# Decode attention: splitting the paged key and value loads over two issuing engines

A Trainium2 kernel in raw Bass, reviewed for correctness before it was run.

## The reference

~~~python
import jax, jax.numpy as jnp
from jax import lax
import numpy as np
D_MODEL = 1024
BATCH = 1
SEQ = 512
DEPTH = 1
DEC_BATCH = 8
DEC_SEQ = 4
PAST_LEN = 4096
PAGE_SIZE = 128
SB_HEADS = 8
SB_HEAD_DIM = 64
SB_WIDTH = SB_HEADS * SB_HEAD_DIM
Q_BLOCK = 128
SB_BIAS_START = -2.0
RET_HEADS = 4
RET_QK_DIM = 128
RET_V_DIM = 256
RET_QK_WIDTH = RET_HEADS * RET_QK_DIM
RET_V_WIDTH = RET_HEADS * RET_V_DIM
RET_CHUNK = 128
ROPE_BASE = 10000.0
PEER_HEADS = 8
PEER_HALF = 128
PEER_QUERY_DIM = 2 * PEER_HALF
N_KEYS = 128
N_EXPERTS = N_KEYS * N_KEYS
PEER_TOPK = 16
PLE_DIM = 256
RMS_EPS = 1e-6
PROJ_SIZES = (SB_WIDTH, SB_WIDTH, SB_WIDTH, RET_QK_WIDTH, RET_QK_WIDTH, RET_V_WIDTH, RET_V_WIDTH, D_MODEL, D_MODEL)
PROJ_SPLITS = tuple(int(s) for s in np.cumsum(PROJ_SIZES)[:-1])
PROJ_WIDTH = int(sum(PROJ_SIZES))
kernel_name = "stickbreak_retention_peer_hybrid_step"
F32 = jnp.float32
def rms_norm(x, g):
    xf = x.astype(F32)
    y = xf * lax.rsqrt(jnp.mean(xf * xf, axis=-1, keepdims=True) + RMS_EPS)
    return (y * g.astype(F32)).astype(x.dtype)
def rotary(x, pos):
    half = x.shape[-1] // 2
    inv = ROPE_BASE ** (-jnp.arange(half, dtype=F32) / half)
    ang = pos.astype(F32)[:, None] * inv[None, :]
    cos = jnp.cos(ang)[None, :, None, :]
    sin = jnp.sin(ang)[None, :, None, :]
    xf = x.astype(F32)
    x1, x2 = xf[..., :half], xf[..., half:]
    return jnp.concatenate([x1 * cos - x2 * sin, x1 * sin + x2 * cos], axis=-1).astype(x.dtype)
def ret_log_gamma():
    return jnp.log1p(-jnp.exp2(-5.0 - jnp.arange(RET_HEADS, dtype=F32)))
def mixer_inputs(x, pos, norm_g, w_in, q_g, k_g):
    B, T, _ = x.shape
    h = rms_norm(x, norm_g)
    proj = h @ w_in
    qa, ka, va, qb, kb, vb, gb, ga_pre, gb_pre = jnp.split(proj, PROJ_SPLITS, axis=-1)
    qa = rms_norm(qa.reshape(B, T, SB_HEADS, SB_HEAD_DIM), q_g)
    ka = rms_norm(ka.reshape(B, T, SB_HEADS, SB_HEAD_DIM), k_g)
    va = va.reshape(B, T, SB_HEADS, SB_HEAD_DIM)
    qb = rotary(qb.reshape(B, T, RET_HEADS, RET_QK_DIM), pos)
    kb = rotary(kb.reshape(B, T, RET_HEADS, RET_QK_DIM), pos) * (RET_QK_DIM ** -0.5)
    vb = vb.reshape(B, T, RET_HEADS, RET_V_DIM)
    return qa, ka, va, qb, kb, vb, gb, ga_pre, gb_pre
def sb_attend(q, k, v, q_pos, k_pos, bias):
    z = jnp.einsum('bqhd,bkhd->bhqk', q.astype(F32), k.astype(F32)) * (q.shape[-1] ** -0.5)
    z = z + bias.astype(F32)[None, :, None, None]
    mask = k_pos[None, :] < q_pos[:, None]
    log_not = jnp.where(mask, jax.nn.log_sigmoid(-z), 0.0)
    suffix = lax.cumsum(log_not, axis=3, reverse=True) - log_not
    a = jnp.where(mask, jnp.exp(jax.nn.log_sigmoid(z) + suffix), 0.0)
    return jnp.einsum('bhqk,bkhd->bqhd', a, v.astype(F32))
def sb_prompt(q, k, v, bias):
    B, S, H, D = q.shape
    nb = S // Q_BLOCK
    qb = q.reshape(B, nb, Q_BLOCK, H, D).transpose(1, 0, 2, 3, 4)
    posb = jnp.arange(S).reshape(nb, Q_BLOCK)
    k_pos = jnp.arange(S)
    out = lax.map(lambda a: sb_attend(a[0], k, v, a[1], k_pos, bias), (qb, posb))
    return out.transpose(1, 0, 2, 3, 4).reshape(B, S, H, D)
def retention_chunk(state, q, k, v):
    C = q.shape[1]
    lg = ret_log_gamma()
    idx = jnp.arange(C, dtype=F32)
    diff = idx[:, None] - idx[None, :]
    causal = diff >= 0
    decay = jnp.where(causal[None], jnp.exp(jnp.where(causal, diff, 0.0)[None] * lg[:, None, None]), 0.0)
    qf, kf, vf = q.astype(F32), k.astype(F32), v.astype(F32)
    scores = jnp.einsum('bihd,bjhd->bhij', qf, kf) * decay[None]
    inner = jnp.einsum('bhij,bjhe->bihe', scores, vf)
    q_decay = jnp.exp((idx[:, None] + 1.0) * lg[None, :])
    cross = jnp.einsum('bihd,bhde->bihe', qf, state) * q_decay[None, :, :, None]
    k_decay = jnp.exp((C - 1.0 - idx)[:, None] * lg[None, :])
    new_state = jnp.exp(C * lg)[None, :, None, None] * state + jnp.einsum('bjhd,bjhe->bhde', kf * k_decay[None, :, :, None], vf)
    return new_state, inner + cross
def retention_prompt(q, k, v):
    B, S, H, DK = q.shape
    nc = S // RET_CHUNK
    to_chunks = lambda t: t.reshape(B, nc, RET_CHUNK, H, t.shape[-1]).transpose(1, 0, 2, 3, 4)
    init = jnp.zeros((B, H, DK, v.shape[-1]), F32)
    final, outs = lax.scan(lambda s, xs: retention_chunk(s, *xs), init, (to_chunks(q), to_chunks(k), to_chunks(v)))
    return final, outs.transpose(1, 0, 2, 3, 4).reshape(B, S, H, v.shape[-1])
def peer_block(h, w_q, sub_keys, u_tab, v_tab):
    T = h.shape[0]
    q = (h @ w_q).reshape(T, PEER_HEADS, 2, PEER_HALF)
    s = jnp.einsum('thcd,hcnd->thcn', q.astype(F32), sub_keys.astype(F32))
    s1, i1 = lax.top_k(s[:, :, 0], PEER_TOPK)
    s2, i2 = lax.top_k(s[:, :, 1], PEER_TOPK)
    cand = (s1[..., :, None] + s2[..., None, :]).reshape(T, PEER_HEADS, PEER_TOPK * PEER_TOPK)
    top, flat = lax.top_k(cand, PEER_TOPK)
    e = jnp.take_along_axis(i1, flat // PEER_TOPK, axis=-1) * N_KEYS + jnp.take_along_axis(i2, flat % PEER_TOPK, axis=-1)
    g = jax.nn.softmax(top, axis=-1)
    u = u_tab[e]
    act = jax.nn.gelu(jnp.einsum('thkd,td->thk', u, h).astype(F32))
    return jnp.einsum('thk,thkd->td', (g * act).astype(h.dtype), v_tab[e])
def peer_apply(h, block, w_q, sub_keys, u_tab, v_tab):
    B, T, D = h.shape
    hb = h.reshape(-1, block, D)
    out = lax.map(lambda t: peer_block(t, w_q, sub_keys, u_tab, v_tab), hb)
    return out.reshape(B, T, D)
def merge_and_channel(x, o_a, o_b, gb, ga_pre, gb_pre, p_emb, block, ret_norm_g, w_a_up, w_b_up, w_out,
                      norm_ffn_g, peer_w_q, peer_sub_keys, peer_u, peer_v, norm_ple_g, w_ple_gate, w_ple):
    B, T, _ = x.shape
    y_a = o_a.astype(x.dtype).reshape(B, T, SB_WIDTH) @ w_a_up
    ob = rms_norm(o_b, ret_norm_g).astype(x.dtype) * jax.nn.silu(gb.reshape(B, T, RET_HEADS, RET_V_DIM))
    y_b = ob.reshape(B, T, RET_V_WIDTH) @ w_b_up
    merged = jax.nn.sigmoid(ga_pre) * y_a + jax.nn.sigmoid(gb_pre) * y_b
    x = x + merged @ w_out
    h2 = rms_norm(x, norm_ffn_g)
    x = x + peer_apply(h2, block, peer_w_q, peer_sub_keys, peer_u, peer_v)
    gate = jax.nn.sigmoid(rms_norm(x, norm_ple_g) @ w_ple_gate)
    return x + gate * (p_emb @ w_ple)
def setup_inputs(seed: int = 0) -> dict:
    key = jax.random.key(seed)
    ks = jax.random.split(key, 32)
    n_pages = PAST_LEN // PAGE_SIZE
    n_used = DEC_BATCH * n_pages
    n_phys = n_used + max(1, n_used // 4)
    nrm = lambda k, shape, scale: jax.random.normal(k, shape, F32) * scale
    gain = lambda k, shape: 1.0 + 0.02 * jax.random.normal(k, shape, F32)
    page_table = jax.random.permutation(ks[7], n_phys)[:n_used].reshape(DEC_BATCH, n_pages).astype(jnp.int32)
    sb_bias = (SB_BIAS_START - jnp.arange(SB_HEADS, dtype=F32))[None, :] + 0.1 * jax.random.normal(ks[24], (DEPTH, SB_HEADS), F32)
    return {
        "x_prompt": nrm(ks[0], (BATCH, SEQ, D_MODEL), 1.0),
        "x_sample": nrm(ks[1], (DEC_BATCH, DEC_SEQ, D_MODEL), 1.0),
        "cache_k": nrm(ks[2], (DEPTH, n_phys, PAGE_SIZE, SB_HEADS, SB_HEAD_DIM), 1.0),
        "cache_v": nrm(ks[3], (DEPTH, n_phys, PAGE_SIZE, SB_HEADS, SB_HEAD_DIM), 1.0),
        "state_ret": nrm(ks[4], (DEPTH, DEC_BATCH, RET_HEADS, RET_QK_DIM, RET_V_DIM), 0.5),
        "page_table": page_table,
        "p_prompt": nrm(ks[5], (DEPTH, BATCH, SEQ, PLE_DIM), 1.0),
        "p_sample": nrm(ks[6], (DEPTH, DEC_BATCH, DEC_SEQ, PLE_DIM), 1.0),
        "norm_mix_g": gain(ks[8], (DEPTH, D_MODEL)),
        "w_in": nrm(ks[9], (DEPTH, D_MODEL, PROJ_WIDTH), D_MODEL ** -0.5),
        "q_norm_g": gain(ks[10], (DEPTH, SB_HEAD_DIM)),
        "k_norm_g": gain(ks[11], (DEPTH, SB_HEAD_DIM)),
        "sb_bias": sb_bias,
        "ret_norm_g": gain(ks[12], (DEPTH, RET_HEADS, RET_V_DIM)),
        "w_a_up": nrm(ks[13], (DEPTH, SB_WIDTH, D_MODEL), SB_WIDTH ** -0.5),
        "w_b_up": nrm(ks[14], (DEPTH, RET_V_WIDTH, D_MODEL), RET_V_WIDTH ** -0.5),
        "w_out": nrm(ks[15], (DEPTH, D_MODEL, D_MODEL), D_MODEL ** -0.5),
        "norm_ffn_g": gain(ks[16], (DEPTH, D_MODEL)),
        "peer_w_q": nrm(ks[17], (DEPTH, D_MODEL, PEER_HEADS * PEER_QUERY_DIM), D_MODEL ** -0.5),
        "peer_sub_keys": nrm(ks[18], (DEPTH, PEER_HEADS, 2, N_KEYS, PEER_HALF), PEER_HALF ** -0.5),
        "peer_u": nrm(ks[19], (DEPTH, N_EXPERTS, D_MODEL), D_MODEL ** -0.5),
        "peer_v": nrm(ks[20], (DEPTH, N_EXPERTS, D_MODEL), PEER_HEADS ** -0.5),
        "norm_ple_g": gain(ks[21], (DEPTH, D_MODEL)),
        "w_ple_gate": nrm(ks[22], (DEPTH, D_MODEL, D_MODEL), D_MODEL ** -0.5),
        "w_ple": nrm(ks[23], (DEPTH, PLE_DIM, D_MODEL), PLE_DIM ** -0.5),
    }
def reference(x_prompt, x_sample, cache_k, cache_v, state_ret, page_table, p_prompt, p_sample,
              norm_mix_g, w_in, q_norm_g, k_norm_g, sb_bias, ret_norm_g, w_a_up, w_b_up, w_out, norm_ffn_g,
              peer_w_q, peer_sub_keys, peer_u, peer_v, norm_ple_g, w_ple_gate, w_ple):
    S = x_prompt.shape[1]
    DB, T = x_sample.shape[0], x_sample.shape[1]
    past_len = page_table.shape[1] * cache_k.shape[2]
    pos_p = jnp.arange(S)
    pos_s = past_len + jnp.arange(T)
    k_pos_s = jnp.arange(past_len + T)
    xp, xs = x_prompt, x_sample
    kp, vp, sp, kn, vn, sn = [], [], [], [], [], []
    for i in range(DEPTH):
        tail = (ret_norm_g[i], w_a_up[i], w_b_up[i], w_out[i], norm_ffn_g[i], peer_w_q[i], peer_sub_keys[i],
                peer_u[i], peer_v[i], norm_ple_g[i], w_ple_gate[i], w_ple[i])
        qa, ka, va, qb, kb, vb, gb, ga_pre, gb_pre = mixer_inputs(xp, pos_p, norm_mix_g[i], w_in[i], q_norm_g[i], k_norm_g[i])
        o_a = sb_prompt(qa, ka, va, sb_bias[i])
        st_p, o_b = retention_prompt(qb, kb, vb)
        xp = merge_and_channel(xp, o_a, o_b, gb, ga_pre, gb_pre, p_prompt[i], Q_BLOCK, *tail)
        kp.append(ka.astype(cache_k.dtype))
        vp.append(va.astype(cache_v.dtype))
        sp.append(st_p.astype(state_ret.dtype))
        qa, ka, va, qb, kb, vb, gb, ga_pre, gb_pre = mixer_inputs(xs, pos_s, norm_mix_g[i], w_in[i], q_norm_g[i], k_norm_g[i])
        k_past = cache_k[i][page_table].reshape(DB, past_len, SB_HEADS, SB_HEAD_DIM)
        v_past = cache_v[i][page_table].reshape(DB, past_len, SB_HEADS, SB_HEAD_DIM)
        k_all = jnp.concatenate([k_past, ka.astype(k_past.dtype)], axis=1)
        v_all = jnp.concatenate([v_past, va.astype(v_past.dtype)], axis=1)
        o_a = sb_attend(qa, k_all, v_all, pos_s, k_pos_s, sb_bias[i])
        st_s, o_b = retention_chunk(state_ret[i].astype(F32), qb, kb, vb)
        xs = merge_and_channel(xs, o_a, o_b, gb, ga_pre, gb_pre, p_sample[i], T, *tail)
        kn.append(ka.astype(cache_k.dtype))
        vn.append(va.astype(cache_v.dtype))
        sn.append(st_s.astype(state_ret.dtype))
    return (xp, xs, jnp.stack(kp), jnp.stack(vp), jnp.stack(sp), jnp.stack(kn), jnp.stack(vn), jnp.stack(sn))
_drawn_inputs = setup_inputs
def setup_inputs(seed=0):
    import zlib
    import numpy as np
    out = dict(_drawn_inputs(seed))
    spreads = {}
    factors = {'q_norm_g': 19.594,
     'k_norm_g': 7.474,
     'ret_norm_g': 10.69,
     'norm_ple_g': 200.0,
     'norm_ffn_g': 9.499}
    for name, (base, spread) in spreads.items():
        noise = np.random.default_rng([zlib.crc32(name.encode()), seed]).standard_normal(out[name].shape)
        drawn = base * np.exp(spread * noise) if base else spread * noise
        out[name] = __import__('jax').numpy.asarray(drawn.astype(out[name].dtype))
    for name, factor in factors.items():
        out[name] = (out[name] * factor).astype(out[name].dtype)
    return out
~~~

## The kernel before

This version passed the check below.

Parts that the change does not touch are left out, as marked.

~~~python
from contextlib import ExitStack
import concourse.bass as bass
from concourse import mybir
F32 = mybir.dt.float32
I32 = mybir.dt.int32
U32 = mybir.dt.uint32
ALU = mybir.AluOpType
ACT = mybir.ActivationFunctionType
AX = mybir.AxisListType
P = 128
D = 1024
DC = D // P
SEQ = 512
PT = SEQ // P
DECB, DECT = 8, 4
NS = DECB * DECT
TILES = PT + 1
TOK = SEQ + NS
H, HD = 8, 64
HP = H // 2
RH, RK, RV = 4, 128, 256
PAGES = 32
PEER_H, TOPK, NKEY = 8, 16, 128
PLE = 256
EPS = 1e-6
FAR = -1.0e30
GONE = -3.0e38
GELU_A, GELU_C = 0.044715, 0.7978845608028654
PAST = PAGES * P
SLOTS = PT * PEER_H + 2
def rows(t):
    return P if t < PT else NS
def cols(t):
    return slice(t * P, t * P + rows(t))
def const_layout():
    sizes = dict(ident=128, tri=128, ones=512, diag_mask=128, decay=RH * 128, q_decay=RH * 128,
# ... lines 37 to 41 left out
    for name, n in sizes.items():
        out[name] = (at, n)
        at += n
    return out, at
CONST_AT, CONST_N = const_layout()
def gammas():
    import math
    return [math.log1p(-(2.0 ** (-5.0 - h))) for h in range(RH)]
def const_array():
    import numpy as np
    c = {n: np.zeros((P, k), np.float32) for n, (_, k) in CONST_AT.items()}
    p = np.arange(P)
# ... lines 54 to 85 left out
    for t in range(TILES):
# ... lines 87 to 90 left out
        c["sin"][:, t * 128 + 64:(t + 1) * 128] = np.sin(ang)
    return np.concatenate([c[n] for n in CONST_AT], axis=1)
W_AT = 5120
W_SIZE = DC * 512
W_BUFS = 3
HT_AT = W_AT + W_BUFS * W_SIZE
OAT_AT = HT_AT + DC * TOK
R = OAT_AT + HP * TOK
ARENA = R + 28800
def bass_decoder_step(nc, ins, outs, consts):
    ctx = ExitStack()
    with ctx:
        arena = ctx.enter_context(nc.sbuf_tensor("arena", [P, ARENA], F32))
        ps = ctx.enter_context(nc.psum_tensor("ps", [P, 8, 512], F32))
        def sem(name):
            return ctx.enter_context(nc.semaphore(name))
        def mem(at, *shape, parts=P, first=0):
# ... lines 108 to 111 left out
            if len(shape) == 1:
                return v
            names = "abcd"[:len(shape)]
            pattern = "p (" + " ".join(names) + ") -> p " + " ".join(names)
            return v.rearrange(pattern, **dict(zip(names, shape)))
        def const(name, *shape):
            at, n = CONST_AT[name]
            return mem(at, *(shape or (n,)))
        def bcast(ap, *shape):
            return ap.to_broadcast([*shape])
        ident = const("ident")
        at = CONST_N
        def param(n):
            nonlocal at
            at += n
            assert at <= W_AT
            return at - n
        qk_gain = mem(param(2 * HD), 2, HD)
        mix_gain = mem(param(DC), DC)
# ... lines 131 to 135 left out
        table = ctx.enter_context(nc.sbuf_tensor("table", [1, DECB * PAGES], I32))
# ... lines 137 to 139 left out
        def w_cols(w, c0):
            return lambda: w[0, :, c0:c0 + 512].rearrange("(c p) n -> p c n", p=P)
        w_in = ins["w_in"]
        W_IN = dict(qa=0, ka=1, va=2, qb=3, kb=4, vb0=5, vb1=6, gb0=7, gb1=8, ga0=9, ga1=10, gp0=11, gp1=12)
# ... lines 144 to 146 left out
        def weight_source(name):
            if name in W_IN:
                return w_in[0, :, W_IN[name] * 512:(W_IN[name] + 1) * 512].rearrange("(c p) n -> p c n", p=P)
            if name in ("au", "pe"):
                w = ins["w_a_up" if name == "au" else "w_ple"]
                return w[0].rearrange("(c p) n -> p c n", p=P)
            w = ins[{"bu": "w_b_up", "wo": "w_out", "wq": "peer_w_q", "pg": "w_ple_gate"}[name[:2]]]
            k = int(name[2])
            return w[0, :, k * 512:(k + 1) * 512].rearrange("(c p) n -> p c n", p=P)
        w_landed = [sem(f"w_landed{k}") for k in range(W_BUFS)]
        last_use = {}
        next_load = [0]
        def load_weights(sp, upto):
            while next_load[0] < min(upto, len(order)):
# ... lines 161 to 165 left out
                c, n = src.shape[1], src.shape[2]
                dst = mem(W_AT + (k % W_BUFS) * W_SIZE, c, n)
                sp.dma_start(dst, src).then_inc(w_landed[k % W_BUFS], 16)
                next_load[0] += 1
        def weights_there(pe, name):
            k = load_no[name]
            pe.wait_ge(w_landed[k % W_BUFS], 16 * (k // W_BUFS + 1))
            return wbuf[k % W_BUFS]
        bank_full = [sem(f"bank_full{b}") for b in range(8)]
        bank_free = [sem(f"bank_free{b}") for b in range(8)]
        bank_uses = [0] * 8
        def take(b):
            bank_uses[b] += 1
            return b, bank_uses[b] - 1
        def pe_claims(pe, use):
            b, k = use
            if k:
                pe.wait_ge(bank_free[b], k)
            return ps[:, b, :]
        def filled(ins_, use):
            ins_.then_inc(bank_full[use[0]], 1)
        def reader_waits(eng, use):
            eng.wait_ge(bank_full[use[0]], use[1] + 1)
            return ps[:, use[0], :]
        def freed(ins_, use):
            ins_.then_inc(bank_free[use[0]], 1)
        def chained(eng, chain):
            def link(ins_):
                ins_.then_inc(chain[0], 1)
                chain[1] += 1
                eng.wait_ge(chain[0], chain[1])
            return link
        dve_chain = [sem("dve_chain"), 0]
        act_chain = [sem("act_chain"), 0]
        stored = sem("stored")
        n_stored = [0]
        def store(eng, dst, src):
            eng.dma_start(dst, src).then_inc(stored, 16)
            n_stored[0] += 1
        def transposes(pe, src, uses, ready, n_ready):
            for t in range(TILES):
                pe.wait_ge(ready, n_ready(t))
                for half in range(2):
# ... lines 209 to 213 left out
                    filled(last, uses[2 * t + half])
        def transposed_to(dve, dst, uses, gain=None):
            for t in range(TILES):
                for half in range(2):
                    bank = reader_waits(dve, uses[2 * t + half])
                    src = bank.rearrange("p (c n) -> p c n", c=4)[:, :, 0:rows(t)]
                    out = dst[:, half * 4:half * 4 + 4, cols(t)]
                    if gain is None:
                        freed(dve.tensor_copy(out, src), uses[2 * t + half])
# ... lines 223 to 237 left out
        uses = [take(n % 8) for n in range(2 * TILES)]
        with nc.Block() as block:
            @block.sync
            def _(sp):
# ... lines 242 to 245 left out
                sp.dma_start(X0[0:NS, PT, :], ins["x_sample"].rearrange("b t d -> (b t) d")).then_inc(x_in, 16)
                with nc.allow_non_contiguous_dma(reason="small parameters"):
                    sp.dma_start(mix_gain, ins["norm_mix_g"][0].rearrange("(c p) -> p c", p=P)).then_inc(small_in, 16)
                    sp.dma_start(ple_gain, ins["norm_ple_g"][0].rearrange("(c p) -> p c", p=P)).then_inc(small_in, 16)
# ... lines 250 to 252 left out
                    for g in range(4):
                        sp.dma_start(bias_col[32 * g:32 * g + 32, :],
                                     ins["sb_bias"][0].rearrange("(h a b) -> h a b", a=1, b=1).to_broadcast([H, DECT, 1])
                                     ).then_inc(small_in, 16)
                sp.dma_start(table[:, :], ins["page_table"].rearrange("b n -> (b n)").rearrange("(a n) -> a n", a=1)).then_inc(small_in, 16)
                load_weights(sp, W_BUFS)
            @block.scalar
# ... lines 260 to 278 left out
        QT = mem(R + 10240, HP, SEQ)
        KT = mem(R + 12288, HP, SEQ)
        V = mem(R + 14336, PT, 512)
        SAMPLE_AT = R + 28000
# ... lines 283 to 285 left out
        SQ = mem(R + 17152, 2, 512)
        QG = mem(R + 18176, 2, 512)
        QK = mem(R + 19200, 3, 512)
# ... lines 289 to 298 left out
        NQK = 2 * TILES
        last_use.update({order[c]: proj[n] for n, (c, t) in enumerate(groups)})
        turn = [take(4 + n % 4) for n in range(NQK)]
        with nc.Block() as block:
            @block.sync
            def _(sp):
                for n in range(NQK):
                    c, t = groups[n]
                    if c == 1:
                        sp.wait_ge(s1_tok, n + 1)
                        dst = outs["k_prompt"][0, 0, cols(t)] if t < PT else outs["k_sample"][0].rearrange("b t h d -> (b t) h d")
                        sp.dma_start(dst.rearrange("n h d -> n (h d)"), QK[0:rows(t), n % 3, :]).then_inc(kst[n % 3], 16)
                for t in range(TILES):
                    b, before = proj[NQK + t]
                    sp.wait_ge(bank_free[b], before + 1)
                    dst = outs["v_prompt"][0, 0, cols(t)] if t < PT else outs["v_sample"][0].rearrange("b t h d -> (b t) h d")
                    store(sp, dst.rearrange("n h d -> n (h d)"), V[:, t, :] if t < PT else Vs[0:NS, :])
                load_weights(sp, 6)
                for k in range(3):
# ... lines 318 to 338 left out
                    full = (QT, KT)[c][:, :, cols(t)] if t < PT else (QTs, KTs)[c]
                    freed(act.activation(full, bank.rearrange("p (c n) -> p c n", c=4)[:, :, 0:rows(t)],
                                         ACT.Copy, scale=(HD ** -0.5 if c == 0 else 1.0)), turn[n])
                for n, (c, t) in enumerate(groups):
                    r = rows(t)
                    bank = reader_waits(act, proj[n])
                    if c < 2:
                        if n >= 2:
                            act.wait_ge(s1_sum, n - 1)
                        act.activation(SQ[0:r, n % 2, :], bank[0:r, :], ACT.Square).then_inc(s1_sq, 1)
                        act.wait_ge(s1_sum, n + 1)
                        act.activation(stat2[0:r, (n % 2) * 8:(n % 2) * 8 + 8], stat[0:r, (n % 2) * 8:(n % 2) * 8 + 8], ACT.Sqrt,
                                       bias=const("eps")[0:r, :], scale=1.0 / HD).then_inc(s1_root, 1)
                    else:
                        freed(act.activation(V[:, t, :] if t < PT else Vs[0:NS, :], bank[0:r, :], ACT.Copy), proj[n])
                    if 3 <= n < NQK + 3:
                        evacuate(n - 3)
            @block.vector
            def _(dve):
                link = chained(dve, dve_chain)
                for n in range(NQK):
                    c, t = groups[n]
                    r = rows(t)
                    so = (n % 2) * 8
                    dve.wait_ge(s1_sq, n + 1)
                    if n >= 2:
                        dve.wait_ge(s1_root, n - 1)
                    dve.tensor_reduce(stat[0:r, so:so + 8], SQ[0:r, n % 2, :].rearrange("p (h d) -> p h d", h=H), AX.X,
                                      ALU.add).then_inc(s1_sum, 1)
                    bank = reader_waits(dve, proj[n])
                    g = qk_gain[0:r, c:c + 1, :].to_broadcast([r, H, HD])
                    qg = QG[0:r, n % 2, :].rearrange("p (h d) -> p h d", h=H)
                    freed(dve.tensor_tensor(qg, bank[0:r, :].rearrange("p (h d) -> p h d", h=H), g, ALU.mult), proj[n])
                    dve.wait_ge(s1_root, n + 1)
                    link(dve.reciprocal(stat[0:r, 16 + so:24 + so], stat2[0:r, so:so + 8]))
                    dve.wait_ge(bank_free[proj[n][0]], proj[n][1] + 1)
                    if n >= 3:
                        dve.wait_ge(bank_full[turn[n - 3][0]], turn[n - 3][1] + 1)
                        if groups[n - 3][0] == 1:
                            dve.wait_ge(kst[n % 3], 16 * sum(1 for m in range(n - 2) if groups[m][0] == 1 and m % 3 == n % 3))
                    inv = stat[0:r, 16 + so:24 + so].unsqueeze(2).to_broadcast([r, H, HD])
                    dve.tensor_tensor(QK[0:r, n % 3, :].rearrange("p (h d) -> p h d", h=H), qg, inv, ALU.mult).then_inc(s1_tok, 1)
        KP = mem(R, 4, 4, 512)
        keys_in = [sem(f"keys_in{r}") for r in range(4)]
        values_in = [sem(f"values_in{r}") for r in range(4)]
        def page_ids(sp, b, half, r):
            return [sp.value_load(table[0:1, bass.ds(b * PAGES + half * 16 + 4 * g + r, 1)],
                                  min_val=0, max_val=ins["cache_k"].shape[1] - 1) for g in range(4)]
        def load_pages(sp, cache, ids, dst, landed):
            pages = ins[cache][0].rearrange("n p h d -> n p (h d)")
            for g in range(4):
                sp.dma_start(dst[:, g, :], pages[bass.ds(ids[g], 1)].rearrange("a p d -> p (a d)")).then_inc(landed, 16)
        WID = [(PT - j) * P for j in range(PT)]
        OFF = [sum(WID[:j]) for j in range(PT)]
        ZW = sum(WID)
        Z2 = mem(R + 17152, 2, ZW)
        E2 = mem(R + 19712, 2, ZW)
        SP2 = mem(R + 22272, 2, ZW)
        A2 = mem(R + 24832, 2, ZW)
        z_put, e_abs, e_exp, e_ln, sp_put, arg_put, a_put = (
            sem("pa_" + n) for n in ("z", "abs", "exp", "ln", "softplus", "arg", "weights"))
        score = {(h, j): take(j) for h in range(H) for j in range(PT)}
        suffix = {}
        for h in range(H):
            for j in range(PT - 1, -1, -1):
                suffix[h, j] = take(4 + len(suffix) % 3)
        attn_out = {h: take(7) for h in range(H)}
        with nc.Block() as block:
            @block.sync
            def _(sp):
                for r in range(4):
                    load_pages(sp, "cache_k", page_ids(sp, 0, 1, r), KP[:, r, :, :], keys_in[r])
            @block.tensor
            def _(pe):
                def scores(h):
                    lo = 64 * (h % 2)
                    for j in range(PT):
                        bank = pe_claims(pe, score[h, j])
                        filled(pe.matmul(bank[:, 0:WID[j]], KT[lo:lo + 64, h // 2, cols(j)],
                                         QT[lo:lo + 64, h // 2, j * P:], start=True, stop=True), score[h, j])
                def suffixes(h):
                    pe.wait_ge(sp_put, h + 1)
                    for j in range(PT - 1, -1, -1):
                        bank = pe_claims(pe, suffix[h, j])
                        last = pe.matmul(bank[:, 0:WID[j]], const("tri"), SP2[:, h % 2, OFF[j]:OFF[j] + WID[j]],
                                         start=True, stop=(j == PT - 1))
                        for k in range(j + 1, PT):
                            last = pe.matmul(bank[:, (k - j) * P:WID[j]], const("ones")[:, 0:P],
                                             SP2[:, h % 2, OFF[k]:OFF[k] + WID[k]], start=False, stop=(k == PT - 1))
                        filled(last, suffix[h, j])
                def outputs(h):
                    lo = 64 * (h % 2)
                    bank = pe_claims(pe, attn_out[h])
                    pe.wait_ge(a_put, h + 1)
                    for j in range(PT):
                        last = pe.matmul(bank[lo:lo + 64, j * P:], V[:, j, h * HD:(h + 1) * HD],
                                         A2[:, h % 2, OFF[j]:OFF[j] + WID[j]], start=(j == 0), stop=(j == PT - 1))
# ... lines 436 to 496 left out
                    act.activation(e, e, ACT.Ln, bias=1.0).then_inc(e_ln, 1)
                def weights(h):
                    act.wait_ge(arg_put, h + 1)
                    if h >= 2:
                        act.wait_ge(bank_full[7], attn_out[h - 2][1] + 1)
                    act.activation(A2[:, h % 2, :], Z2[:, h % 2, :], ACT.Exp).then_inc(a_put, 1)
                def keep(h):
                    lo = 64 * (h % 2)
                    bank = reader_waits(act, attn_out[h])
                    freed(act.activation(oaT[lo:lo + 64, h // 2, 0:SEQ], bank[lo:lo + 64, :], ACT.Copy), attn_out[h])
                softplus_parts(0)
                for h in range(H):
                    weights(h)
                    if h + 1 < H:
                        softplus_parts(h + 1)
                    if h >= 1:
                        keep(h - 1)
                keep(H - 1)
        VP = mem(R + 8192, 4, 4, 512)
        KPT = mem(R + 16384, 2, HP, 512)
        Zd, Ed, Cd, Ad = (mem(R + 20480 + 512 * n, 512) for n in range(4))
        AdT = mem(R + 22528, 4, P)
        Od = mem(R + 23040, 512)
        Qb = mem(R + 23552, HP, NS)
        Zn, En, Cn, An, AnT = (mem(R + 23680 + NS * n, NS) for n in range(5))
        tot = mem(R + 23840, 4)
        q_block, keys_turned, keys_kept, scores_done = (
            sem("d_" + n) for n in ("q_block", "keys_turned", "keys_kept", "scores_done"))
        zn_full, z_free, z_put, ln_put, sp_put, act_step = (
            sem("d_" + n) for n in ("zn_full", "z_free", "z_put", "ln_put", "softplus_put", "act_step"))
        scanned, new_total, total_put, carry_full, carry_put, arg_put = (
            sem("d_" + n) for n in ("scanned", "new_total", "total_put", "carry_full", "carry_put", "argument_put"))
        a_put, a_turned, a_kept, values_used = (
            sem("d_" + n) for n in ("weights_put", "weights_turned", "weights_kept", "values_used"))
        an_put, an_turned, an_kept, o_copied, o_turned, o_kept, q_zero = (
            sem("d_" + n) for n in ("new_weights_put", "new_weights_turned", "new_weights_kept", "o_copied",
                                    "o_turned", "o_kept", "q_zero"))
        with nc.Block() as block:
            @block.sync
            def _(sp):
                def load_keys(b, half):
                    for r in range(4):
                        ids = page_ids(sp, b, half, r)
                        sp.wait_ge(keys_turned, b * (8 * HP) + HP * (4 * (1 - half) + r + 1))
                        load_pages(sp, "cache_k", ids, KP[:, r, :, :], keys_in[r])
                def load_values(b, half):
                    for r in range(4):
                        ids = page_ids(sp, b, half, r)
                        sp.wait_ge(values_used, b * 2 + (2 - half))
                        load_pages(sp, "cache_v", ids, VP[:, r, :, :], values_in[r])
                with sp.Fori(0, DECB - 1) as b:
                    load_keys(b, 0)
                    load_values(b, 1)
                    load_keys(b + 1, 1)
                    load_values(b, 0)
                load_keys(DECB - 1, 0)
                load_values(DECB - 1, 1)
                load_values(DECB - 1, 0)
            @block.tensor
            def _(pe):
                pe.sem_inc(keys_turned, 4 * HP)
                pe.sem_inc(values_used, 1)
                def turn_keys(b, half, r):
                    n = 4 * (1 - half) + r
                    pe.wait_ge(keys_in[r], b * 128 + 64 * (2 - half))
                    for hp in range(HP):
                        pe.wait_ge(keys_kept, b * (8 * HP) + (HP * n + hp + 1))
                        for g in range(4):
                            last = pe.transpose(ps[:, hp, g * P:(g + 1) * P], KP[:, r, g, hp * P:(hp + 1) * P], ident)
                        last.then_inc(keys_turned, 1)
                def scores(b, half, r):
                    n = 4 * (1 - half) + r
                    pe.wait_ge(keys_kept, b * (8 * HP) + (HP * n + 2 * HP))
                    if r == 0:
                        pe.wait_ge(z_free, b * 2 + (2 - half))
                    for hp in range(HP):
                        for g in range(4):
                            last = pe.matmul(ps[32 * g:32 * g + 32, 4, r * P:(r + 1) * P], Qb[:, hp, :],
                                             KPT[:, r % 2, hp, g * P:(g + 1) * P], start=(hp == 0), stop=(hp == HP - 1),
                                             skip_group_check=True)
                    last.then_inc(scores_done, 1)
                def new_scores(b):
                    pe.wait_ge(q_block, b * 2 + 2)
                    for hp in range(HP):
                        last = pe.matmul(ps[0:NS, 6, 0:NS], Qb[:, hp, :], KTs[:, hp, :], start=(hp == 0), stop=(hp == HP - 1))
                    last.then_inc(zn_full, 1)
                def new_weights(b):
                    pe.wait_ge(an_put, b + 1)
                    pe.transpose(ps[0:NS, 6, P:2 * P], An, ident).then_inc(an_turned, 1)
                def carry(b, half):
                    m = 1 - half
                    pe.wait_ge(total_put, b * 2 + (m + 1))
                    pe.matmul(ps[:, 5, 64:65], const("spread")[0:NS, :], tot[0:NS, 2:3], start=True, stop=False)
                    if half == 0:
                        pe.matmul(ps[:, 5, 64:65], const("carry_all"), tot[:, 0:1], start=False, stop=False)
                    pe.matmul(ps[:, 5, 64:65], const("carry_in"), tot[:, m:m + 1], start=False,
                              stop=True).then_inc(carry_full, 1)
                def turn_weights(b, half, b2=None):
                    m = 1 - half
                    pe.wait_ge(a_put, b * 2 + (m + 2))
                    pe.wait_ge(a_kept, b * 2 + (m + 1))
                    if half == 1:
                        pe.wait_ge(an_kept, b + 1)
# ... lines 600 to 604 left out
                def weigh_values(b, half):
# ... lines 606 to 611 left out
                    for r in range(4):
                        pe.wait_ge(values_in[r], b * 128 + 64 * (m + 1))
                        for g in range(4):
                            last = pe.matmul(ps[32 * g:32 * g + 32, 7, :], AdT[:, r, 32 * g:32 * g + 32], VP[:, r, g, :],
                                             start=(half == 1 and r == 0 and g > 0), stop=(half == 0 and r == 3),
                                             skip_group_check=True)
                    last.then_inc(values_used, 1)
                def turn_output(b):
                    pe.wait_ge(o_copied, b + 2)
# ... lines 621 to 645 left out
                for r in range(4):
                    if r < 3:
                        turn_keys(0, 1, r + 1)
                    scores(0, 1, r)
                with pe.Fori(0, DECB - 1) as b:
                    period(b, 1, b, 0)
                    period(b, 0, b + 1, 1)
# ... lines 653 to 658 left out
            def _(act):
# ... lines 660 to 681 left out
                def weights(b, half):
# ... lines 683 to 685 left out
                    act.wait_ge(a_turned, b * 2 + (m + 1))
                    act.wait_ge(values_used, b * 2 + (m + 1))
                    act.activation(AdT.rearrange("p r n -> p (r n)"), ps[:, 6, :], ACT.Copy).then_inc(a_kept, 1)
                def copy_output(b):
                    act.wait_ge(values_used, b * 2 + 3)
                    act.activation(Od, ps[:, 7, :], ACT.Copy).then_inc(o_copied, 1)
                def period(b, half, b2, half2):
# ... lines 693 to 709 left out
                new_weights(0)
                with act.Fori(0, DECB - 1) as b:
                    period(b, 1, b, 0)
                    period(b, 0, b + 1, 1)
# ... lines 714 to 718 left out
            def _(dve):
# ... lines 720 to 728 left out
                def queries(b):
                    for j in range(2):
                        own = qb_flat[64 * j:64 * j + 64, DECT * j:DECT * j + 1]
                        dst = bass.AP(own.tensor, own.offset, [list(own.ap[0]), [NS + 2 * DECT, HP], [1, DECT]])
                        dve.tensor_copy(dst, QTs[64 * j:64 * j + 64, :, bass.ds(b * DECT, DECT)]).then_inc(q_block, 1)
                def new_keys(b):
                    dve.wait_ge(zn_full, b + 1)
                    dve.scalar_tensor_tensor(out=Zn[0:NS, :], in0=ps[0:NS, 6, 0:NS], scalar=bias_col[0:NS, :],
                                             in1=const("new_mask")[0:NS, bass.ds(b * NS, NS)], op0=ALU.add,
                                             op1=ALU.min).then_inc(z_put, 1)
                    dve.wait_ge(ln_put, b * 3 + 1)
# ... lines 740 to 770 left out
                def output(b):
                    dve.wait_ge(o_turned, b + 1)
                    for j in range(2):
                        src = ps[64 * j:64 * j + 64, 5, 256:288].rearrange("p (a j t) -> p a j t", a=HP, j=2)[:, :, j, :]
                        dve.tensor_copy(oaT[64 * j:64 * j + 64, :, bass.ds(b * DECT + SEQ, DECT)], src).then_inc(o_kept, 1)
                queries(0)
                new_keys(0)
                with dve.Fori(0, DECB - 1) as b:
                    logits(b, 1)
                    sums(b, 1)
# ... lines 781 to 790 left out
        QBT = mem(R, RH, TOK)
        KBT = mem(R + 2176, RH, TOK)
        KB = mem(R + 4352, TILES, 512)
        VB = mem(R + 6912, TILES, D)
        RAW = mem(R + 17152, 2, 512)
        RC = mem(R + 18176, 2, 512)
        RS = mem(R + 19200, 2, 512)
        QR = mem(R + 20224, 3, 512)
# ... lines 799 to 804 left out
        def rotated(n):
            c, t = groups_rope[n]
            return QR[:, n % 3, :] if c == 0 else KB[:, t, :]
        groups_rope = groups
        with nc.Block() as block:
            @block.sync
            def _(sp):
# ... lines 812 to 866 left out
        OB = mem(R + 12032, TILES, D)
        SD = mem(R + 17152, 2, P)
        QS = mem(R + 17408, 2, P)
        KD = mem(R + 17664, 2, P)
        ST = mem(R + 17920, RH, RV)
        SB = mem(R + 18944, 2, RH, RV)
        SO = mem(R + 20992, 2, RH, RV)
        QSs = mem(R + 23040, RH, NS)
        QM = mem(R + 23168, RH, DECB, NS)
        KM = mem(R + 24192, 2, RH, P)
        SDs = mem(R + 25216, RH, NS)
        JUNK = mem(R + 25344, 2, RV)
# ... lines 879 to 882 left out
        NW = len(work)
# ... lines 884 to 894 left out
        ob_put = sem("ob_put")
        with nc.Block() as block:
            @block.sync
            def _(sp):
# ... lines 899 to 979 left out
            def _(dve):
# ... lines 981 to 1008 left out
                for b in range(DECB):
                    if b >= 2:
                        dve.wait_ge(so_out[b % 2], 16 * (b // 2))
                    for h in range(RH):
# ... lines 1013 to 1016 left out
                        if h % 2:
                            dve.wait_ge(so_put, RH * b + h + 1)
                            dve.sem_inc(bank_free[s_st[b][h // 2][0]], 1)
            @block.gpsimd
            def _(pool):
                for m, (c, h) in enumerate(work):
                    if m >= 2:
                        pool.wait_ge(bank_full[st_use[m - 2][0]], st_use[m - 2][1] + 1)
                    pool.tensor_tensor(QS[:, m % 2, :], QBT[:, h, cols(c)], const("q_decay", RH, P)[:, h, :], ALU.mult).then_inc(qs_put, 1)
                    pool.tensor_tensor(KD[:, m % 2, :], KB[:, c, h * P:(h + 1) * P],
                                       const("k_decay")[:, h:h + 1].to_broadcast([P, P]), ALU.mult).then_inc(kd_put, 1)
                pool.tensor_tensor(QSs, QBT[:, :, SEQ:], const("s_q_decay", RH, NS), ALU.mult).then_inc(qss_put, 1)
                pool.wait_ge(qss_put, 1)
                for h in range(RH):
                    pool.tensor_tensor(QM[:, h, :, :], QSs[:, h:h + 1, :].to_broadcast([P, DECB, NS]),
                                       const("s_block", DECB, NS), ALU.mult).then_inc(qm_put, 1)
                for b in range(DECB):
                    if b >= 2:
                        u = s_st[b - 2][1]
                        pool.wait_ge(bank_full[u[0]], u[1] + 1)
                    pool.tensor_tensor(KM[0:NS, b % 2], KB[0:NS, PT, :].rearrange("p (h d) -> p h d", h=RH),
                                       const("s_k_decay", DECB, RH)[0:NS, b, :].unsqueeze(2).to_broadcast([NS, RH, P]),
                                       ALU.mult).then_inc(km_put, 1)
        OBT = mem(R, DC, TOK)
        GATE = mem(R + 17152, 2, 512)
# ... lines 1042 to 1046 left out
        inv_put = sem("ob_inverse")
        with nc.Block() as block:
            @block.sync
            def _(sp):
# ... lines 1051 to 1102 left out
        SG = mem(R + 4352, TILES, 512)
        M = mem(R + 17152, TILES, D)
        MTMP = mem(R + 22272, 2, 512)
# ... lines 1106 to 1109 left out
        gate_put, product, merged = sem("merge_gate"), sem("merge_product"), sem("merged")
        with nc.Block() as block:
            @block.sync
            def _(sp):
# ... lines 1114 to 1133 left out
            def _(dve):
                for k in range(1, len(seq), 2):
                    n = seq[k][1]
                    for t in range(TILES):
# ... lines 1138 to 1141 left out
                        dve.wait_ge(bank_free[b], before + 1)
                        dst = M[0:r, t, n * 512:(n + 1) * 512]
                        if k < 4:
                            ins_ = dve.tensor_tensor(dst, bank[0:r, :], SG[0:r, t, :], ALU.mult)
                        else:
                            if m >= 2 * TILES + 2:
# ... lines 1148 to 1152 left out
                        if k > 4:
                            dve.tensor_tensor(dst, dst, MTMP[0:r, m % 2, :], ALU.add).then_inc(merged, 1)
        X = mem(R + 7040, TILES, D)
        MT = mem(R + 12160, DC, TOK)
# ... lines 1157 to 1164 left out
        x8_in, gain8_in, m_ready, x1_put, sq8, root8, inv8, h2_put = (
            sem("out_" + n) for n in ("x_in", "gain_in", "m_ready", "x1", "squares", "root", "inverse", "h2"))
        with nc.Block() as block:
            @block.sync
            def _(sp):
# ... lines 1170 to 1216 left out
        KEYS = mem(R, 2 * PEER_H, P)
        KEYT = mem(R + 2048, 2 * PEER_H, P)
        QP = mem(R + 4096, 2, SEQ)
        QPs = mem(R + 5120, 2 * PEER_H, NS)
        XS = mem(R + 5632, D)
        S_AT = R + 12160
        S = mem(S_AT, SLOTS, 2, NKEY)
        NB = 2 * PEER_H
# ... lines 1225 to 1231 left out
        keys9_in, keyt_put, h2_spread, xs_put = (sem("peer_" + n) for n in ("keys_in", "keys_turned", "h2_spread", "x_saved"))
        with nc.Block() as block:
            @block.sync
            def _(sp):
# ... lines 1236 to 1287 left out
            def _(dve):
# ... lines 1289 to 1293 left out
                for nb in range(NB):
                    h, c = nb // 2, nb % 2
                    bank = reader_waits(dve, s_use[nb])
                    dst = S[:, 0:PT * PEER_H, c, :].rearrange("p (t h) n -> p t h n", h=PEER_H)[:, :, h, :]
                    freed(dve.tensor_copy(dst, bank.rearrange("p (t n) -> p t n", t=PT)), s_use[nb])
                bank = reader_waits(dve, ss_use)
                freed(dve.tensor_copy(S[:, PT * PEER_H:, :, :].rearrange("p a c n -> p (a c n)"), bank), ss_use)
        RING = TOPK
        ring = [mem(W_AT + k * D, D) for k in range(RING)]
        assert W_AT + RING * D <= OAT_AT
        HCUR = mem(R, 2, D)
# ... lines 1305 to 1312 left out
        SC = small(2, 2, NKEY)
        SR = small(2, NKEY)
        MV, MIF, PF, E12 = small(2, TOPK), small(2, TOPK), small(2, TOPK), small(2, TOPK)
        MI = small(2, TOPK).bitcast(U32)
        PH = small(2, TOPK).bitcast(U32)
        CAND, CANDR, OH = small(TOPK, TOPK), small(TOPK * TOPK), small(2, TOPK, TOPK)
        TOP, EF, A2_, A3_, A4_, EX, R1_, AG = (small(TOPK) for _ in range(8))
        POS = small(TOPK).bitcast(U32)
        IDX = small(2, TOPK).bitcast(I32)
        G16, A16, W16 = small(2, TOPK), small(2, TOPK), small(2, TOPK)
        NEGM, SUM, RSUM = small(2), small(2), small(2)
# ... lines 1324 to 1329 left out
        TK_STEPS, GL_STEPS = 25, 7
        u_rows, v_rows = ins["peer_u"][0], ins["peer_v"][0]
        with nc.Block() as block:
            @block.gpsimd
            def _(pool):
                def gather(table, p, i_needed, used):
                    pool.wait_ge(idx_put, i_needed)
                    pool.sem_inc(gather_turn, 1)
                    for k in range(RING):
                        if k % 4 == 0 and used is not None:
                            pool.wait_ge(ring_used, used + (k + 4))
                            pool.sem_inc(gather_turn, 1)
                        pool.indirect_dma_start(ring[k], None, table, bass.IndirectOffsetOnAxis(ap=IDX[:, p, k:k + 1], axis=0)).then_inc(row_in[k], 16)
                def slot(i, p, last=False):
                    gather(v_rows, p, i + 1, i * 32)
# ... lines 1345 to 1452 left out
            def _(act):
# ... lines 1454 to 1461 left out
                def h2_copy(t, p):
                    act.activation(HCUR[:, p, :], mem(R + 22272, TILES * D)[:, bass.ds(t * D, D)], ACT.Copy).then_inc(hcur_put, 1)
                def gelu_part(i):
                    act.wait_ge(cube_put, i + 1)
# ... lines 1466 to 1480 left out
        XN = mem(R + 12160, TILES, D)
        PB = mem(R + 17280, TILES, PLE)
        PBT = mem(R + 18560, 2, TOK)
        GT = mem(R + 19648, 2, 512)
        TP = mem(R + 20672, 2, 512)
# ... lines 1486 to 1578 left out
_INS = ["x_prompt", "x_sample", "cache_k", "cache_v", "state_ret", "page_table", "p_prompt", "p_sample",
        "norm_mix_g", "w_in", "q_norm_g", "k_norm_g", "sb_bias", "ret_norm_g", "w_a_up", "w_b_up", "w_out",
        "norm_ffn_g", "peer_w_q", "peer_sub_keys", "peer_u", "peer_v", "norm_ple_g", "w_ple_gate", "w_ple"]
_OUTS = [("y_prompt", (1, SEQ, D)), ("y_sample", (DECB, DECT, D)),
         ("k_prompt", (1, 1, SEQ, H, HD)), ("v_prompt", (1, 1, SEQ, H, HD)), ("ret_prompt", (1, 1, RH, RK, RV)),
         ("k_sample", (1, DECB, DECT, H, HD)), ("v_sample", (1, DECB, DECT, H, HD)), ("ret_sample", (1, DECB, RH, RK, RV))]
def kernel(**inputs):
# ... lines 1586 to 1591 left out
    for name in _INS:
        a = _np.ascontiguousarray(inputs[name])
        arrays[f"in_{name}_dram"] = a
        ins[name] = nc.dram_tensor(f"in_{name}_dram", a.shape, _mybir.dt.from_np(a.dtype), kind="ExternalInput").ap()
    c = const_array()
    arrays["in_consts_dram"] = c
    consts = nc.dram_tensor("in_consts_dram", c.shape, _mybir.dt.from_np(c.dtype), kind="ExternalInput").ap()
    for name, shape in _OUTS:
        outs[name] = nc.dram_tensor(f"out_{name}_dram", shape, _mybir.dt.float32, kind="ExternalOutput").ap()
# ... lines 1601 to 1604 left out
~~~

## The change

The sample-token attention streams cached key and value pages from DRAM by page number. The change leaves the key pages on the sync queue and issues the value pages from the otherwise idle gpsimd queue, with the page ids loaded on whichever engine starts the copy. Neither stream then sits behind the other's semaphore waits, so values can be fetched as soon as their buffer is free. With its own queue, the value stream also becomes one plain loop over all eight sequences.

~~~diff
--- before.py
+++ after.py
@@ -380,15 +380,15 @@
                     dve.tensor_tensor(QK[0:r, n % 3, :].rearrange("p (h d) -> p h d", h=H), qg, inv, ALU.mult).then_inc(s1_tok, 1)
         KP = mem(R, 4, 4, 512)
         keys_in = [sem(f"keys_in{r}") for r in range(4)]
         values_in = [sem(f"values_in{r}") for r in range(4)]
-        def page_ids(sp, b, half, r):
-            return [sp.value_load(table[0:1, bass.ds(b * PAGES + half * 16 + 4 * g + r, 1)],
+        def page_ids(eng, b, half, r):
+            return [eng.value_load(table[0:1, bass.ds(b * PAGES + half * 16 + 4 * g + r, 1)],
                                   min_val=0, max_val=ins["cache_k"].shape[1] - 1) for g in range(4)]
-        def load_pages(sp, cache, ids, dst, landed):
+        def load_pages(eng, cache, ids, dst, landed):
             pages = ins[cache][0].rearrange("n p h d -> n p (h d)")
             for g in range(4):
-                sp.dma_start(dst[:, g, :], pages[bass.ds(ids[g], 1)].rearrange("a p d -> p (a d)")).then_inc(landed, 16)
+                eng.dma_start(dst[:, g, :], pages[bass.ds(ids[g], 1)].rearrange("a p d -> p (a d)")).then_inc(landed, 16)
         WID = [(PT - j) * P for j in range(PT)]
         OFF = [sum(WID[:j]) for j in range(PT)]
         ZW = sum(WID)
         Z2 = mem(R + 17152, 2, ZW)
@@ -538,21 +538,22 @@
                     for r in range(4):
                         ids = page_ids(sp, b, half, r)
                         sp.wait_ge(keys_turned, b * (8 * HP) + HP * (4 * (1 - half) + r + 1))
                         load_pages(sp, "cache_k", ids, KP[:, r, :, :], keys_in[r])
+                with sp.Fori(0, DECB - 1) as b:
+                    load_keys(b, 0)
+                    load_keys(b + 1, 1)
+                load_keys(DECB - 1, 0)
+            @block.gpsimd
+            def _(pool):
                 def load_values(b, half):
                     for r in range(4):
-                        ids = page_ids(sp, b, half, r)
-                        sp.wait_ge(values_used, b * 2 + (2 - half))
-                        load_pages(sp, "cache_v", ids, VP[:, r, :, :], values_in[r])
-                with sp.Fori(0, DECB - 1) as b:
-                    load_keys(b, 0)
+                        ids = page_ids(pool, b, half, r)
+                        pool.wait_ge(values_used, b * 2 + (2 - half))
+                        load_pages(pool, "cache_v", ids, VP[:, r, :, :], values_in[r])
+                with pool.Fori(0, DECB) as b:
                     load_values(b, 1)
-                    load_keys(b + 1, 1)
                     load_values(b, 0)
-                load_keys(DECB - 1, 0)
-                load_values(DECB - 1, 1)
-                load_values(DECB - 1, 0)
             @block.tensor
             def _(pe):
                 pe.sem_inc(keys_turned, 4 * HP)
                 pe.sem_inc(values_used, 1)
~~~

## The check

The check is the build for the chip, then a run in the instruction-level simulator with its race detector on. The run must end, and the outputs must be finite and agree with the reference within bounds. The ways it can end:

A. it passes
B. a data race: two accesses to the same memory (SBUF, PSUM or DRAM) that nothing orders, a PSUM bank conflict among them
C. a semaphore race: a wait that different increments can meet, or an increment or clear that is not ordered with a wait and can change what the wait sees
D. deadlock or hang: instructions wait on each other for ever, whether the build finds the cycle, the simulator stops, or the run times out
E. NaN or inf turns up in an output or on the way
F. wrong values: finite, but they differ from the reference by more than the check allows
G. a read of memory that was never written or still holds another tile's data, or an access out of bounds
H. the build refuses the kernel: no space, an operand or instruction that the hardware rules do not allow, or a check of the builder such as low-precision accumulation
I. the chip stops the program with an error

## The review, before the run

**VP, the value buffer (riskiest).** Gpsimd DMAs write it and `weigh_values` on PE reads it.
- PE starts with `pe.sem_inc(values_used, 1)` and adds one on the last matmul of each half.
- `pool.wait_ge(values_used, b * 2 + (2 - half))` asks for 1, 2, 3, 4, … 15, 16 over b = 0..7. Each half is overwritten only after the previous half's matmuls finish.
- The last wait is 16, while the counter ends at 1 + 16 = 17. No wait is out of reach.

**values_in[r].** Each half adds 4 × 16 = 64. PE waits for `b * 128 + 64 * (m + 1)`, that is 64, 128, … 1024.
- Four DMAs share one semaphore, but the wait needs all four.
- The next four are not issued until `values_used` rises, which follows PE's waits on all four r. A later half cannot fill an earlier count.

**Loop shape.** The old order was (b,1), (b,0) for b = 0..6 plus a tail for b = 7. `pool.Fori(0, DECB)` gives the same sixteen halves in the same order. The largest table index is 7·32 + 16 + 12 + 3 = 255, inside the 256 entries.

**Keys.** The loop gives (0,0), (1,1), (1,0), … (7,1), with the tail `load_keys(DECB - 1, 0)`.
- Half (0,1) was already loaded in the block before.
- `keys_turned` starts at 16. The wait for (0,0,r) is 20 + 4r, met by `turn_keys(0,1,r)`. The wait for (b+1,1,r) is 32(b+1) + 4(r+1), met by `turn_keys(b,0,r)`.
- Each `keys_in[r]` load still follows PE's use of the previous one.

**Deadlock.** The two streams no longer wait behind each other, which only removes edges. Keys depend on PE transposes and values on PE value matmuls. PE's waits on both were satisfiable under the stricter order.

**Entry to the block.** This is the one real change of order. The first VP load used to sit behind `load_keys(0, 0)`, hence behind PE transposes in this block. It now needs only the initial `sem_inc`.
- VP covers R+8192 to R+16384, on top of QT, KT and V of the prompt attention.
- Those engine reads belong to the preceding block, so the barrier between blocks must include gpsimd. The retention block already relies on that: its first `pool.tensor_tensor` reads `QBT` from an earlier block with no wait.

**V stores, the least trusted place.** The `v_prompt` stores read V by DMA from the sync queue and count on `stored`.
- VP later overwrites V, and the overwrite now comes from another queue.
- If no engine waits for `stored` before the decode block, shared-queue order no longer covers the pair.
- The wait would belong beside the `kst` waits that close that sync program, in lines not shown. DMAs on one queue are not ordered for completion anyway (the Trainium skill, "DMA: Bandwidth & Descriptors"), so the passing version probably waits explicitly. This suspicion is not fully closed.

**Table.** `table` is written once by DMA in the first block. The sync engine's later reads passed the check. Whichever engine waited for that load, the block barriers carry the order to gpsimd.

**Gpsimd as issuer.** The copies are fp32 to fp32 into SBUF with 2 KiB rows, with no cast and no transpose.
- Sixteen page copies of 128 rows resemble the sixteen row gathers this queue already issues in the expert block.
- Register-valued waits and loops are already used on this engine there.
- It needs 32 page ids per trip, against the 64 that sync held in its old loop.
- VectorE port locking can delay descriptor writing (the Trainium skill, "SBUF — State Buffer"), but that costs time only.

**Other hazards.** The shapes, PSUM banks, accumulation flags and arithmetic are untouched. PE reads VP only after `values_in`, so no bytes are read unwritten. No other buffer of this block overlaps VP: `KPT` starts at R+16384 and `KP` ends at R+8192.

Chances: A 84%, B 7%, C 2%, D 2%, E 0.5%, F 0.5%, G 1%, H 2.5%, I 0.5%.

Forecast: A.

## The result

The version failed with a data race.

~~~text
RaceCondition: Single-core race (core 0)
WRITE(arena) without proper synchronization with prior op READ(arena) that updates stored to 16, but this WRITE only waited on stored >= 0. Both are SDMA packets (numbered per (queue, engine) ring, over the whole run, in the order their producers registered them): prior is packets on HWDGE queue of SP (qSPDynamicHW) engines 0,1,2,3,4,5,6,7,8,9,10,11,12,13,14,15 (#24 on engine 0); current is packets on SWDGE queue 0 (qPoolDynamic) engines 0,1,2,3,4,5,6,7,8,9,10,11,12,13,14,15 (#12 on engine 0): different DMA queues, and nothing but a waited semaphore orders packets across queues. Remedy: wait t [cut]
Prior Instruction I-221 :  SP DMACopy wait:S[bank_free2]>=4 out=[dt.float32@out_v_prompt_dram_set:[[512, 128], [1, 512]]] in=[dt.float32@arena_set+38272:[[52736, 128], [1, 512]]] queue=qSPDynamicHW mode=Copy oob_is_err=True cce_op=AluOpType.bypass single_packet=False ant_dge_precooked=True  update:S[stored]+=16
Current Instruction I-2737 :  PL DMACopy out=[dt.float32@arena_set+38272:[[52736, 128], [1, 512]], R64[Pool_bcreg0_lo:Pool_bcreg0_hi]] in=[dt.float32@in_cache_v_dram_set:R[Pool_tmp_2735][[512, 128], [1, 512]], R64[Pool_bcreg0_lo:Pool_bcreg0_hi]] queue=qPoolDynamic mode=Copy oob_is_err=True cce_op=AluOpType.bypass single_packet=False ant_dge_precooked=False  update:S[values_in3]+=16
~~~

## The repair

A later version passed the same check. Against the failing version:

~~~diff
--- before.py
+++ after.py
@@ -544,18 +544,19 @@
                     load_keys(b + 1, 1)
                 load_keys(DECB - 1, 0)
             @block.gpsimd
             def _(pool):
                 def load_values(b, half):
                     for r in range(4):
                         ids = page_ids(pool, b, half, r)
                         pool.wait_ge(values_used, b * 2 + (2 - half))
                         load_pages(pool, "cache_v", ids, VP[:, r, :, :], values_in[r])
+                pool.wait_ge(stored, 16 * n_stored[0])
                 with pool.Fori(0, DECB) as b:
                     load_values(b, 1)
                     load_values(b, 0)
             @block.tensor
             def _(pe):
                 pe.sem_inc(keys_turned, 4 * HP)
                 pe.sem_inc(values_used, 1)
                 def turn_keys(b, half, r):
                     n = 4 * (1 - half) + r
~~~

## Why

**The two accesses.** The start of the arena region is R = 5120 + 3·4096 + 8·544 + 4·544 = 23936.

- The reported address 38272 is R + 14336. That is the start of `V = mem(R + 14336, PT, 512)`, so `V[:, 0, :]`.
- `VP = mem(R + 8192, 4, 4, 512)` has 2048 words per `r`. Row `r = 3` starts at R + 8192 + 6144 = R + 14336, so the same address is `VP[:, 3, 0, :]`.
- `VP[:, 3]` and `V` cover the same 2048 words.

The prior instruction, I-221, is the sync engine's `store(sp, …, V[:, t, :] …)` for t = 0. Its destination is `out_v_prompt_dram`, and it takes `stored` to 16. The current instruction, I-2737, is gpsimd's `load_pages(pool, "cache_v", ids, VP[:, r, :, :], values_in[r])` with r = 3 and g = 0, and it updates `values_in3`. If the tool counts packets from zero, one per copy and engine, `#12` is the first trip: three values of `r` times four of `g` come before it.

**Why nothing orders them.** The only wait in `load_values` is `pool.wait_ge(values_used, b * 2 + (2 - half))`. On the first half it asks for 1, which `pe.sem_inc(values_used, 1)` supplies at once. It says nothing about the store. The barrier between blocks holds back engines, but a DMA already issued can still be reading SBUF. The message agrees that nothing orders the pair: the write "only waited on stored >= 0", and "nothing but a waited semaphore orders packets across queues".

**Why the earlier version passed.** It issued both the V stores and the value loads from `sp`, so they shared `qSPDynamicHW`. Within one queue of one DMA engine, a later descriptor's completion guarantees that an earlier one has finished reading, though not writing (the Trainium skill, "DMA: Bandwidth & Descriptors"). The store reads V and the load writes it, so queue order can cover this pair, given that each of the 16 engines serves the same partitions in both copies. The first value load also sat behind `load_keys(0, 0)`. Its `keys_turned` waits follow PE's waits on key loads that `sp` issued on the same queue after the stores, and by the same rule their completion means that the stores had finished reading. Moving the value loads to the gpsimd queue removed that order and put nothing in its place.

**The repair.** One line does it: `pool.wait_ge(stored, 16 * n_stored[0])`, before the gpsimd loop. Every value load of every trip follows it in gpsimd's program order. If the five copies of `for t in range(TILES)` are the only stores counted by then, it waits for 80.

The full count matters because all stores share one semaphore, and an intermediate value does not tell which of them has landed. The wait also covers the store from `Vs`, whose definition is not among the shown lines. This cures the race, since the full count is reached only after the data of every counted store has landed. The repair contains no other changed line.

In the failing change, the renaming of `sp` to `eng` and the reshaped key loop have nothing to do with the fault. The key loads stay on the sync queue.

**What is not settled.** The tool reports one pair. The copies with g = 1 to 3 overlap the stores of t = 1 to 3 in the same way, but no message shows them. How the checker treated the shared queue is inferred from the pass of the earlier version and the wording of the message.

## On a chip

It could do harm: no order between the two queues is guaranteed, so a value page could land in V before the store has read it, and `v_prompt` would then hold cache values with no error raised. This rests on the DMA page cited above, where the completion semaphore is the ordering a kernel author has, and on the tool's message that nothing but a waited semaphore orders packets across queues. The store is issued a whole attention block earlier, so the window is probably narrow in practice; that is an inference from the code, not run.

## The review in hindsight

The review named the cause and then chose A, with 7% on B. It wrote that the overwrite "now comes from another queue" and that "shared-queue order no longer covers the pair" unless someone waits for `stored`.

The step that went wrong is: "DMAs on one queue are not ordered for completion anyway … so the passing version probably waits explicitly." The page it cites says that, when a later descriptor on the same queue of one engine completes, an earlier one is guaranteed to have finished reading, though not writing. This pair is a read followed by a write, so the shared queue could account for the earlier pass, which was therefore no evidence of a wait.

Two shown places pointed the other way. The key stores, whose buffer is reused inside the block, have their own `kst` semaphores and a wait before reuse. The V stores go through `store`, which bumps `stored` and counts the store, and neither `load_values` nor any other shown line waits for it.

The address arithmetic was also within reach: V coincides exactly with `VP[:, 3]`, and the first wait on `values_used` is met by the initial `sem_inc`. The lines left out could still have held a wait, but a suspicion left open in that state called for far more weight on B than 7%.

## What to carry to other kernels

When a DMA moves to another issuing engine, list every earlier DMA on the old queue that touches the same bytes. A store that reads a buffer and a later load that overwrites it may have been resting on their shared queue alone, which helps only where the same DMA engine handles the same bytes in both copies. Across queues a waited semaphore orders them, and it is the order to rely on within a queue too. A block barrier and a semaphore for the new buffer's own consumers do not cover a store issued from the sync queue and still in flight from the buffer that lay there before. If several stores share one semaphore, wait for its full count before the first overwrite.
